# A change to a kernel

A Trainium2 kernel in raw Bass. Each change is traced through the code before it is run; then its result is given, and at the end why.

## The inputs

From the reference program:

~~~python
D_MODEL = 1024
BATCH = 1
SEQ = 256
DEPTH = 2
HGRN_HEADS = 4
HGRN_DIM = 128
HGRN_WIDTH = HGRN_HEADS * HGRN_DIM
RET_HEADS = 4
RET_DIM = 128
RET_WIDTH = RET_HEADS * RET_DIM
SWA_Q_HEADS = 8
SWA_KV_HEADS = 2
SWA_DIM = 64
SWA_Q_WIDTH = SWA_Q_HEADS * SWA_DIM
SWA_KV_WIDTH = SWA_KV_HEADS * SWA_DIM
WINDOW = 128
SWA_BLOCK = 128
N_BRANCHES = 3
CHUNK = 64
ROPE_THETA = 10000.0
N_MEM = 256
X_HEADS = 4
X_DIM = D_MODEL // X_HEADS
PEER_HEADS = 8
PEER_N_KEYS = 128
PEER_N_EXPERTS = PEER_N_KEYS * PEER_N_KEYS
PEER_TOPK = 16
PEER_QDIM = 256
PEER_HALF = PEER_QDIM // 2
PEER_TOK_BLOCK = 128
EPS = 1e-6
NEG_BIG = -1e30
TINY = 1e-30
IN_SIZES = (HGRN_WIDTH,) * 4 + (RET_WIDTH,) * 4 + (SWA_Q_WIDTH, SWA_KV_WIDTH, SWA_KV_WIDTH, N_BRANCHES * D_MODEL)
IN_COLS = int(sum(IN_SIZES))
IN_SPLITS = tuple(int(c) for c in np.cumsum(IN_SIZES)[:-1])
kernel_name = 'hybrid_hgrn2_retnet_swa_peer'
_drawn_inputs = setup_inputs
def setup_inputs(seed: int = 0) -> dict:
    key = jax.random.key(seed)
    ks = jax.random.split(key, 24)
    f32 = jnp.float32
    nrm = lambda k, shape, scale: jax.random.normal(k, shape, f32) * scale
    gain = lambda k, shape: 1.0 + 0.02 * jax.random.normal(k, shape, f32)
    offset = jax.random.randint(ks[2], (BATCH, 1), 0, 4096, dtype=jnp.int32)
    positions = offset + jnp.arange(SEQ, dtype=jnp.int32)[None, :]
    return {
        'x': nrm(ks[0], (BATCH, SEQ, D_MODEL), 1.0),
        'mem': nrm(ks[1], (BATCH, N_MEM, D_MODEL), 1.0),
        'positions': positions,
        'ln_mix': gain(ks[3], (DEPTH, D_MODEL)),
        'w_in': nrm(ks[4], (DEPTH, D_MODEL, IN_COLS), D_MODEL ** -0.5),
        'lb_param': nrm(ks[5], (DEPTH, HGRN_WIDTH), 1.0),
        'hgrn_norm': gain(ks[6], (DEPTH, HGRN_WIDTH)),
        'swa_sinks': nrm(ks[7], (DEPTH, SWA_Q_HEADS), 0.5),
        'w_br_hgrn': nrm(ks[8], (DEPTH, HGRN_WIDTH, D_MODEL), HGRN_WIDTH ** -0.5),
        'w_br_ret': nrm(ks[9], (DEPTH, RET_WIDTH, D_MODEL), RET_WIDTH ** -0.5),
        'w_br_swa': nrm(ks[10], (DEPTH, SWA_Q_WIDTH, D_MODEL), SWA_Q_WIDTH ** -0.5),
        'w_out': nrm(ks[11], (DEPTH, D_MODEL, D_MODEL), D_MODEL ** -0.5),
        'ln_xq': gain(ks[12], (DEPTH, D_MODEL)),
        'ln_xkv': gain(ks[13], (DEPTH, D_MODEL)),
        'w_xq': nrm(ks[14], (DEPTH, D_MODEL, D_MODEL), D_MODEL ** -0.5),
        'w_xk': nrm(ks[15], (DEPTH, D_MODEL, D_MODEL), D_MODEL ** -0.5),
        'w_xv': nrm(ks[16], (DEPTH, D_MODEL, D_MODEL), D_MODEL ** -0.5),
        'w_xo': nrm(ks[17], (DEPTH, D_MODEL, D_MODEL), D_MODEL ** -0.5),
        'ln_ffn': gain(ks[18], (DEPTH, D_MODEL)),
        'peer_wq': nrm(ks[19], (DEPTH, D_MODEL, PEER_HEADS * PEER_QDIM), D_MODEL ** -0.5),
        'peer_keys': nrm(ks[20], (DEPTH, 2, PEER_HEADS, PEER_N_KEYS, PEER_HALF), PEER_HALF ** -0.5),
        'peer_u': nrm(ks[21], (DEPTH, PEER_N_EXPERTS, D_MODEL), D_MODEL ** -0.5),
        'peer_v': nrm(ks[22], (DEPTH, PEER_N_EXPERTS, D_MODEL), PEER_HEADS ** -0.5),
        'ln_final': gain(ks[23], (D_MODEL,)),
    }
def setup_inputs(seed=0):
    import zlib
    import numpy as np
    out = dict(_drawn_inputs(seed))
    spreads = {}
    factors = {'swa_sinks': 4.165, 'ln_xq': 3.651, 'ln_xkv': 3.042, 'ln_final': 2.904}
    for name, (base, spread) in spreads.items():
        noise = np.random.default_rng([zlib.crc32(name.encode()), seed]).standard_normal(out[name].shape)
        drawn = base * np.exp(spread * noise) if base else spread * noise
        out[name] = jnp.asarray(drawn.astype(out[name].dtype))
    for name, factor in factors.items():
        out[name] = (out[name] * factor).astype(out[name].dtype)
    return out
~~~

## The kernel

This version passes the check below. Parts that the changes do not touch are left out, as marked.

~~~python
from contextlib import ExitStack
import numpy as np
import concourse.bass as bass
from concourse import mybir
ALU = mybir.AluOpType
ACT = mybir.ActivationFunctionType
AX = mybir.AxisListType
F32 = mybir.dt.float32
F32R = mybir.dt.float32r
BF16 = mybir.dt.bfloat16
I32 = mybir.dt.int32
U32 = mybir.dt.uint32
P = 128
D = 1024
KC = D // P
T = 256
# ... lines 17 to 21 left out
HEADS = 4
SWA_DIM = 64
N_MEM = 256
XH = 4
PH = 8
TOPK = 16
NK = 128
SLOTS = 4
AHEAD = 96
BATCH = 4
CHUNK = 16
CHUNKS = T // CHUNK
BATCHES = T // BATCH
GB = 8
PURE = 8
HEAD = 4
CANDS = HEAD * TOPK + (TOPK - HEAD) * HEAD
MIXED = 2
ALONE = PURE * SLOTS + 2
WOVEN = 28
TURN = 2 * AHEAD - NK
G_RQ, G_RK, G_RV, G_RG, G_SQ, G_SKV, G_HF, G_HQ, G_HI, G_HG = range(10)
G_GATE = 10
G_BR0, G_LATE, G_BR1, G_BR2 = 15, 16, 17, 18
G_BR = (G_BR0, G_BR1, G_BR2)
G_OUT, G_XK, G_XQ, G_XV, G_XO = 19, 21, 23, 25, 27
G_WQ = 29
G_AHEAD = 33
G_MAIN = G_AHEAD + AHEAD // SLOTS
N_MAIN = (NK - AHEAD) // 2
G_TAIL = G_MAIN + N_MAIN
N_TAIL = AHEAD // SLOTS
GROUPS = G_TAIL + N_TAIL
T_RQ, T_RV, T_RG, T_SQ, T_SKV, T_HF, T_HQ, T_HI, T_HG, T_GATE = 0, 8, 10, 14, 18, 20, 24, 28, 30, 34
T_LATE = 58
T_BR = (54, 62, 66)
T_OUT, T_XK, T_XQ, T_XV, T_XO, T_WQ, TILES = 70, 78, 86, 94, 98, 106, 122
P_RV, P_HI, P_XV, PAIRS = 0, 1, 2, 4
SQUARES = KC + KC + KC // 2
GATES_OF = (0, KC, 2 * KC)
LEVELS = (0, 1, 2, 4, 8, 16, 32, 64, 128)
def lay_constants():
    f = np.float32
    lin = np.arange(64, dtype=f) * (f(1) / f(63))
# ... lines 66 to 79 stand in the diff
    decay = np.zeros((P, HEADS, 3 * P))
    for h in range(HEADS):
        decay[:, h, 0:P] = np.where(t >= s, np.exp(gamma[h] * (t - s)), 0)
        decay[:, h, P:2 * P] = np.exp(gamma[h] * (t + P - s))
        decay[:, h, 2 * P:] = decay[:, h, 0:P]
    decay *= P ** -0.5
    level = np.zeros((P, 7, P), np.int32)
    for i, m in enumerate(LEVELS[1:8]):
        level[:, i] = (s // (2 * m) == t // (2 * m)) & ((s // m) % 2 == 0) & ((t // m) % 2 == 1)
    window = np.zeros((P, 3 * P), f)
    window[:, 0:P] = np.where(t <= s, 0, NEG_BIG)
# ... lines 91 to 97 stand in the diff
    ctx = ExitStack()
    with ctx:
        def sb(name, shape, dt=F32):
            return ctx.enter_context(nc.sbuf_tensor(name, shape, dt))
        sems = {}
        def sem(name):
            if name not in sems:
                sems[name] = ctx.enter_context(nc.semaphore(name))
            return sems[name]
        x = sb("x", [P, KC, T])
        ring = sb("ring", [P, SLOTS, D])
        w_hi = sb("w_hi", [P, SLOTS, D], F32R)
        w_lo = sb("w_lo", [P, SLOTS, D], F32R)
        h_r = sb("h_r", [P, 2, KC, T], F32R)
        with nc.sbuf_tensor("o_r", [P, 6144], F32R) as o_r:
            pass
        o_f = sb("o_f", [P, 6144])
        freq = sb("freq", [P, 2])
        ident = sb("ident", [P, P])
        iota = sb("iota", [P, P], BF16)
        iota_f = sb("iota_f", [P, P])
        ones = sb("ones", [P, P])
        zeros = sb("zeros", [P, P], BF16)
        smalls = sb("smalls", [P, DEPTH, 44])
        small = sb("small", [P, 44])
        gains = {"mix": 0, "xq": 8, "xkv": 16, "ffn": 24}
        hgain = small[:, 32:36]
        sink = small[:, 36:44]
        lower_all = sb("lower_all", [P, DEPTH, HEADS])
        low = sb("low", [P, HEADS])
        oml = sb("oml", [P, HEADS])
        eps_pair = sb("eps", [P, 2])
        eps, spare = eps_pair[:, 0:1], eps_pair[:, 1:2]
        rinv = sb("rinv", [P, T])
        minv = sb("minv", [P, N_MEM])
        negm = sb("negm", [P, 8])
        mx = sb("mx", [P, 8])
        rsum = sb("rsum", [P, 8])
        esink = sb("esink", [P, 8])
        with nc.sbuf_tensor("arena_r", [P, 27392], F32R) as arena_r:
            pass
        arena = sb("arena", [P, 27392])
        def part(at, *shape, dt=F32, of=arena):
            n = int(np.prod(shape)) // (2 if dt is BF16 else 1)
            v = of[:, at:at + n]
            if of is arena and dt is not F32:
                v = v.bitcast(dt)
            if len(shape) == 1:
                return v
            names = "abcd"[:len(shape)]
            return v.rearrange(f"p ({' '.join(names)}) -> p {' '.join(names)}",
                               **{k: n for k, n in zip(names, shape)})
        rq = part(0, HEADS, T)
        rk = part(1024, HEADS, T)
        rtmp = part(2048, HEADS, T)
        st = part(3072, HEADS, 3 * P)
        rv = part(4608, NT, 512)
        rg = part(5632, HEADS, T)
        rgs = part(6656, HEADS, T)
        hf = part(7680, HEADS, T)
        hq = part(8704, HEADS, T)
        hi = part(9728, NT, 512)
        hg = part(10752, HEADS, T)
        wqk = part(11776, 5, T)
        wv = part(14336, NT, P)
        gates = part(14592, 24, T)
        sv_cols = part(20480, T)
        decay = part(20736, HEADS, 3 * P)
        level_mask = part(22272, 7, P, dt=I32)
        window = part(23168, 3 * P)
        cosb = part(23552, 2, T)
        sinb = part(24064, 2, T)
# ... lines 170 to 176 stand in the diff
        cum = part(4608, 4 * T)
        kin = part(5632, 4 * T)
        hgs = rgs
        qin = part(13056, 4 * T)
        left = part(0, 4 * T)
        right = part(1024, 4 * T)
        span = part(2048, 4 * T)
        small_f = part(8704, 4 * T)
        hgo = part(2048, HEADS, T)
        square = part(14592, KC, T)
        h = part(16640, KC, T)
        xq = part(0, KC, T)
        xp = part(2048, 8, N_MEM)
        xpt = part(4096, XH, 2, T)
        mem = part(24832, KC, N_MEM)
        kT = part(11776, KC, N_MEM)
        xv = part(18688, NT, D)
        keys = part(20736, 2 * PH, NK)
        actv = part(0, AHEAD, T)
        kscore = part(10240, 2, NT, SLOTS, NK)
        pq = part(14336, 2 * SLOTS, T)
        cand = part(16640, PH, CANDS)
        candw = part(17536, PH, CANDS)
        hot = part(18688, P, TOPK)
        place = part(20736, 3, P)
        cidx = part(21760, PH, TOPK, dt=U32)
        cij = part(21888, 2, P, dt=U32)
        cbest = part(22272, NT, PH, TOPK)
        gsum = part(22528, NT, PH)
        work = part(22784, NT, SLOTS, NK)
        best = part(23808, NT, PH, 2, TOPK)
        idx = part(24320, NT, PH, 2, TOPK, dt=U32)
        sel = part(22784, NT, 3, P)
        col2 = part(26624, T)
        w_head_r = part(26880, T, of=arena_r)
        one1 = part(5120, 2, BATCH, P, of=o_r)
        one2 = part(24576, 2, BATCH, 2, P, of=arena_r)
        stage = part(1024, 2, NK, CHUNK, of=o_f)
        gate_tiles = part(1024, 2, CHUNKS, GB, CHUNK, of=o_f)
        y_rows = part(0, NT, D)
# ... lines 217 to 228 left out
        bank = ctx.enter_context(nc.psum_tensor("banks", [P, 8, 512], F32))
# ... lines 230 to 245 left out
        def pview(b, banks, pattern, **k):
            return bank[:, b:b + banks, :].rearrange("p b n -> p (b n)").rearrange(pattern, **k)
# ... lines 248 to 253 left out
        def table_out(parity):
            return pview(6 - 4 * parity, 2, "p (t u b) -> p t u b", t=BATCH, u=2)
# ... lines 256 to 258 left out
        def bc(ap, axis, n):
            s = list(ap.shape)
            s.insert(axis, n)
            return ap.unsqueeze(axis).to_broadcast(s)
# ... lines 263 to 268 left out
        def _(sp):
# ... lines 270 to 278 left out
            for dst, src in ((freq[:, :], a["c_freq"]), (ident[:, :], a["c_ident"]), (iota_f[:, :], a["c_iota"])):
                sp.dma_start(dst, src).then_inc(sem("consts"), 16)
# ... lines 281 to 285 left out
            for l in range(DEPTH):
# ... lines 287 to 322 left out
                if l + 1 == DEPTH:
                    sp.dma_start(gfin, a["gfin"].partition_broadcast(P).rearrange("p a d -> p (a d)")
# ... lines 325 to 346 left out
        def _(pe):
            pe.wait_ge(sem("setup_dve"), 1)
            for n in range(24):
                pe.matmul(bank[:, 1, :], zeros[:, :], bc(zeros[:, :], 1, 4), start=True, stop=True)
# ... lines 351 to 353 left out
            def rms_sums(src, chunks, ready, at, out):
                pe.wait_ge(ready, at)
                for k in range(chunks):
                    m = pe.matmul(out, ones[:, :], src[:, k, :], start=(k == 0), stop=(k == chunks - 1))
# ... lines 358 to 373 left out
            for l in range(DEPTH):
                def ev(name, n=1, per=1):
                    pe.wait_ge(sem(name), l * per + n)
# ... lines 377 to 382 left out
                def all_free(n):
                    pe.wait_ge(sem("bank_free"), l * TILES + n + 2)
# ... lines 385 to 390 left out
                def feature_tile(g, s, n, src, norm=None, pairs=None, parts=None):
                    wait_tile(g, s)
                    bank_free(n)
                    for k in range(KC):
# ... lines 395 to 397 left out
                            ev(parts, k + 1, KC)
                        if pairs and k % 2 == 0:
                            ev(pairs, k // 2 + 1, KC // 2)
                        m = product3(tile_out(s), weights(s, k), [v[:, k, :] for v in src], k == 0, k == KC - 1)
                    m.then_inc(sem(f"slot{s}_used"), 1)
                def wide_tile(g, s, n, src, pairs=None):
                    wait_tile(g, s)
                    bank_free(n)
                    for k in range(KC):
                        if pairs and k % 2 == 0:
                            ev(pairs, k // 2 + 1, KC // 2)
                        hi, lo = weights(s, k)
                        pe.matmul(wide_out(s), hi, src[:, :, k, :], start=(k == 0), stop=False)
                        m = pe.matmul(tile_out(s), lo, src[:, 0, k, :], start=False, stop=(k == KC - 1))
                    m.then_inc(sem(f"slot{s}_used"), 1)
                def token_group(g, n, src):
                    for s in range(SLOTS):
                        wait_tile(g, s)
                        for t in range(NT):
                            if s == 0:
                                bank_free(n + t)
                            for c in range(2):
                                k = 2 * s + c
                                m = product3(bank[:, 4 + t, :], [v[:, k, t * P:(t + 1) * P] for v in src],
                                             [w[:, s, c * 512:(c + 1) * 512] for w in (w_hi, w_lo)], k == 0, k == KC - 1)
                            if t:
                                m.then_inc(sem(f"slot{s}_used"), 1)
                            elif s == SLOTS - 1:
                                m.then_inc(sem("token_half"), 1)
                def group(g, n, tile, src):
                    for s in range(SLOTS):
                        tile(g, s, n + s, src)
                def groups(g0, count, n0, tile, src):
                    settle()
                    with pe.Fori(0, count) as i:
                        group(g0 + i, n0 + i * SLOTS, tile, src)
                settle()
                for t in range(2 * SLOTS):
                    feature_tile(G_RQ + t // SLOTS, t % SLOTS, T_RQ + t, u_r, parts=None if t else "u_ready")
                    if t == 0:
# ... lines 438 to 450 stand in the diff
                for hd in range(HEADS):
                    pe.matmul(bank[:, hd, 0:2 * P], rk[:, hd, 0:P], rq[:, hd, :], start=True, stop=True)
                    m = pe.matmul(bank[:, hd, 2 * P:3 * P], rk[:, hd, P:T], rq[:, hd, P:T], start=True, stop=True)
                m.then_inc(sem("ret_scored"), 1)
                group(G_SQ, T_SQ, feature_tile, hr)
                for s in range(2):
                    feature_tile(G_SKV, s, T_SKV + s, hr)
                for s in range(2, SLOTS):
                    wait_tile(G_SKV, s)
                    pe.sem_inc(sem(f"slot{s}_used"), 1)
                def weighted(values, out0):
                    for hd in range(HEADS):
                        o = pview(out0, 2, "p (h t) -> p h t", h=HEADS)[:, hd, :]
                        v = values[:, :, hd * P:(hd + 1) * P]
                        pe.matmul(o[:, 0:P], v[:, 0, :], st[:, hd, 0:P], start=True, stop=True)
                        pe.matmul(o[:, P:T], v[:, 0, :], st[:, hd, P:2 * P], start=True, stop=False)
                        m = pe.matmul(o[:, P:T], v[:, 1, :], st[:, hd, 2 * P:3 * P], start=False, stop=True)
                    return m
# ... lines 469 to 478 stand in the diff
                group(G_HF, T_HF, feature_tile, hr)
                ev("win_roped")
                ev("ret_squared")
                for j in range(2):
                    m = pe.matmul(bank[:, j, :], ones[:, :], rtmp[:, 2 * j:2 * j + 2, :], start=True, stop=True)
                m.then_inc(sem("ret_normsum"), 1)
                group(G_HQ, T_HQ, feature_tile, hr)
                def window_scores(half):
                    p0 = half * SWA_DIM
                    for j in range(4):
                        q = wqk[p0:p0 + SWA_DIM, j, :]
                        k = wqk[p0:p0 + SWA_DIM, 4, :]
                        pe.matmul(bank[:, j, 0:P], q[:, 0:P], k[:, 0:P], start=True, stop=True)
                        m = pe.matmul(bank[:, j, P:3 * P], q[:, P:T], k, start=True, stop=True)
                    m.then_inc(sem("win_scored"), 1)
                def window_turn(half):
                    ev("win_probs", half + 1, 2)
                    for j in range(4):
                        for n in range(3):
                            m = pe.transpose(bank[:, j, n * P:(n + 1) * P], wp[:, j, n * P:(n + 1) * P], ident[:, :])
                    m.then_inc(sem("win_turned"), 1)
                def window_values(half):
                    ev("win_turned_out", half + 1, 2)
                    p0 = half * SWA_DIM
                    o = pview(6, 2, "p (h t) -> p h t", h=4)
                    for j in range(4):
                        v = wv[:, :, p0:p0 + SWA_DIM]
                        pe.matmul(o[p0:p0 + SWA_DIM, j, 0:P], v[:, 0, :], wpt[:, j, 0:P], start=True, stop=True)
                        pe.matmul(o[p0:p0 + SWA_DIM, j, P:T], v[:, 0, :], wpt[:, j, P:2 * P], start=True, stop=False)
                        m = pe.matmul(o[p0:p0 + SWA_DIM, j, P:T], v[:, 1, :], wpt[:, j, 2 * P:3 * P],
                                      start=False, stop=True)
                    m.then_inc(sem("win_summed"), 1)
                ev("ret_rooted")
                ev("sv_out")
                window_scores(0)
                token_group(G_HI, T_HI, hr)
                ev("ret_out")
                if l == 0:
                    rms_sums(square, KC, sem("mem_squared"), 1, bank[:, 6, 0:T]).then_inc(sem("mem_summed"), 1)
                feature_tile(G_HG, 0, T_HG, hr)
# ... lines 519 to 532 left out
                def level(i, left=left, right=right):
                    ev("level_ready", i + 1, 9)
                    for j in range(HEADS * NT):
                        m = pe.matmul(pview(0, 2, "p (j t) -> p j t", j=8)[:, j, :], left[:, j * P:(j + 1) * P],
# ... lines 537 to 544 left out
                level(0, kin, qin)
                for q in range(12):
                    feature_tile(G_GATE + 2 + q // SLOTS, q % SLOTS, T_GATE + 8 + q, hr)
                    if q % 3:
                        i = q // 3 * 2 + q % 3
                        if i < 8:
                            level(i)
                        else:
                            level_across()
                def branch_group(b):
                    all_free(T_BR[b])
# ... lines 556 to 568 left out
                all_free(T_LATE)
# ... lines 570 to 587 left out
                for hd in range(XH):
                    all_free(T_XQ + 2 * hd + 2)
# ... lines 590 to 604 left out
                for k in range(KC):
                    if k in (0, 4):
                        all_free(T_XO - 2 if k == 0 else T_XO)
# ... lines 608 to 689 left out
                for b in range(4):
                    pe.matmul(bank[:, b, :], zeros[:, :], bc(zeros[:, :], 1, 4), start=True, stop=True)
# ... lines 692 to 696 left out
                def down(g, s, n, parity):
                    wait_tile(g, s)
                    pe.wait_ge(sem("gated"), l * NK + n + 1)
                    for t in range(NT):
                        for u, v in ((0, 0), (1, 0), (0, 1)):
                            for half in range(2):
                                m = pe.matmul(bank[:, 2 * t + half, :], gated_r[v][:, parity, t * P:(t + 1) * P],
                                              (w_hi, w_lo)[u][:, s, half * 512:(half + 1) * 512],
# ... lines 705 to 726 left out
        def _(act):
            def high_part(g, s):
                loaded(act, g, s)
                act.activation(w_hi[:, s, :], ring[:, s, :], ACT.Copy).then_inc(sem(f"high{s}"), 1)
            act.sem_inc(sem("bank_free"), 2)
            act.sem_inc(sem("up_free"), 2)
            act.sem_inc(sem("keys_out"), 2)
            act.sem_inc(sem("keys_read"), 2)
            act.sem_inc(sem("spread_free"), 2)
            for parity in range(2):
                act.sem_inc(sem(f"gates_kept{parity}"), 16)
            act.wait_ge(sem("lb_shifted"), 1)
            act.activation(lbp, lower_all[:, :, :], ACT.Exp).then_inc(sem("lb_exp"), 1)
            act.activation(spare[:, :], eps[:, :], ACT.Sqrt)
            def squares(b):
                act.activation(square[:, 2 * b:2 * b + 2, :], x[:, 2 * b:2 * b + 2, :], ACT.Square
                               ).then_inc(sem("squared"), 1)
            def unscaled_high(b, gain):
                for k in (2 * b, 2 * b + 1):
                    act.activation(u_r[0][:, k, :], x[:, k, :], ACT.Copy, scale=gain[:, k:k + 1]).then_inc(sem("u_high"), 1)
            high_part(0, 0)
            act.wait_ge(sem("small_loaded"), 16)
            for b in range(KC // 2):
                act.wait_ge(sem(f"x{2 * b}_loaded"), 16)
                unscaled_high(b, smalls[:, 0, 0:KC])
                if b:
                    squares(b - 1)
            high_part(0, 1)
            squares(KC // 2 - 1)
            high_part(0, 2)
            def take_root(n, b=6):
                act.wait_ge(sem("summed"), n + 1)
                act.activation(rinv[:, :], bank[:, b, 0:T], ACT.Sqrt, bias=eps[:, :], scale=1.0 / D
                               ).then_inc(sem("rooted"), 1)
            for l in range(DEPTH):
                def ev(name, n=1, per=1):
                    act.wait_ge(sem(name), l * per + n)
                def copied(n):
                    act.wait_ge(sem("bank_free"), l * TILES + n + 2)
                def split_next(g, s):
                    used(act, l * GROUPS + g, s)
                    high_part(l * GROUPS + g + 1, s)
                def parts(src, dst, made, at, per, done):
                    ev(made, at, per)
# ... lines 771 to 778 stand in the diff
                    split_next(G_RQ + t // SLOTS, t % SLOTS)
                    if t < SLOTS:
                        pair_high(0, t)
                    if t == SLOTS:
                        for dst, src in ((decay, a["c_decay"]), (level_mask, a["c_level"]), (window, a["c_window"])):
                            act.dma_start(dst, src).then_inc(sem("tables"), 16)
                        act.dma_start(mem, a["mem"]).then_inc(sem("mem_loaded"), 16)
                def evac(g, s, dst):
                    used(act, l * GROUPS + g, s)
                    act.activation(dst, tile_out(s).rearrange("p (a t) -> p a t", a=dst.shape[1]), ACT.Copy
                                   ).then_inc(sem("bank_free"), 1)
                    high_part(l * GROUPS + g + 1, s)
                def evac_low(g, s, dst):
                    used(act, l * GROUPS + g, s)
                    act.activation(dst, wide_out(s)[:, 1:2, :], ACT.Copy).then_inc(sem("low_out"), 1)
                    high_part(l * GROUPS + g + 1, s)
                def evac_group(g, out, n0=0):
                    for s in range(SLOTS):
                        evac(g, s, out(n0 + s))
                def evac_groups(g0, count, out):
                    with act.Fori(0, count) as i:
                        evac_group(g0 + i, out, i * SLOTS)
                def pass_group(g):
                    for s in range(SLOTS):
                        split_next(g, s)
                def by_feature(dst):
                    return lambda n: dst[:, bass.ds(n, 1), :]
                def token_half(t, g, n, dst):
                    if t == 0:
                        ev("token_half", n + 1, PAIRS)
                    else:
                        used(act, l * GROUPS + g, SLOTS - 1)
                    act.activation(dst(t), bank[:, 4 + t, :], ACT.Copy).then_inc(sem("bank_free"), 1)
                    if t:
                        high_part(l * GROUPS + g + 1, SLOTS - 1)
                def token_halves(g, n, dst):
                    for t in range(NT):
                        token_half(t, g, n, dst)
                ev("angles", 2, 4)
                act.activation(sinb[:, 0, :], sinb[:, 0, :], ACT.Sin).then_inc(sem("trig"), 1)
                act.activation(cosb[:, 0, :], cosb[:, 0, :], ACT.Sin).then_inc(sem("trig"), 1)
# ... lines 820 to 824 left out
                act.activation(sinb[:, 1, :], sinb[:, 1, :], ACT.Sin).then_inc(sem("trig"), 1)
                act.activation(cosb[:, 1, :], cosb[:, 1, :], ACT.Sin).then_inc(sem("trig"), 1)
                copied(T_SQ)
                act.activation(rgs, rg, ACT.Sigmoid).then_inc(sem("ret_sig"), 1)
                evac_group(G_SQ, by_feature(wqk))
                evac(G_SKV, 0, sv_cols.rearrange("p (a t) -> p a t", a=1))
                evac(G_SKV, 1, wqk[:, 4:5, :])
# ... lines 832 to 834 left out
                ro = pview(6, 2, "p (h t) -> p h t", h=HEADS)
# ... lines 836 to 840 left out
                act.activation(rrms, pview(0, 2, "p (h t) -> p h t", h=HEADS), ACT.Sqrt, bias=eps[:, :],
                               scale=1.0 / P).then_inc(sem("ret_rooted"), 1)
                evac_group(G_HQ, by_feature(hq))
                def window_exp(half, heads=range(4)):
                    ev("win_max", half + 1, 2)
                    for j in heads:
                        for t, (c0, c1) in enumerate(((0, P), (P, 3 * P))):
# ... lines 848 to 852 left out
                def window_turned(half):
                    ev("win_turned", half + 1, 2)
                    act.activation(wpt, bank[:, 0:4, 0:3 * P], ACT.Copy).then_inc(sem("win_turned_out"), 1)
                def window_out(half):
                    ev("win_summed", half + 1, 2)
                    p0 = half * SWA_DIM
                    act.activation(branch_r[0][p0:p0 + SWA_DIM, 1, :, :],
                                   pview(6, 2, "p (h t) -> p h t", h=4)[p0:p0 + SWA_DIM], ACT.Copy
# ... lines 861 to 874 left out
                for n, (dst, src, scale) in enumerate(((cum, hf, 1.0), (kin, hf, -1.0), (qin, hq, 1.0))):
                    act.activation(dst, src.rearrange("p h t -> p (h t)"), ACT.Sigmoid, scale=scale
# ... lines 877 to 1098 left out
                def y_out(t, half):
                    act.activation(y_rows[:, t, half * 512:(half + 1) * 512], bank[:, 2 * t + half, :], ACT.Copy
                                   ).then_inc(sem(f"y_out{t}{half}"), 1)
# ... lines 1102 to 1129 left out
        def _(dve):
            chained = [0]
            def link(ins):
                chained[0] += 1
                ins.then_inc(sem("setup_chain"), 1)
                dve.wait_ge(sem("setup_chain"), chained[0])
            dve.memset(eps[:, :], EPS)
            dve.memset(zeros[:, :], 0.0)
# ... lines 1138 to 1186 left out
            for l in range(DEPTH):
                def link(ins):
                    chained[0] += 1
                    ins.then_inc(sem("chain"), 1)
                    dve.wait_ge(sem("chain"), chained[0])
                def ev(name, n=1, per=1):
                    dve.wait_ge(sem(name), l * per + n)
# ... lines 1194 to 1197 left out
                def low_of(dst, src, hi, high, at, per, done):
                    ev(high, at, per)
                    dve.tensor_tensor(dst, src, hi, ALU.subtract).then_inc(sem(done), 1)
# ... lines 1201 to 1205 left out
                c2 = float(np.float32(two_pi - c1).view(np.uint32).__and__(np.uint32(0xFFFFF000)).view(np.float32))
                c3 = float(np.float32(two_pi - c1 - c2))
                magic = 1.5 * 2.0 ** 23
                pi = float(np.nextafter(np.float32(np.pi), np.float32(0)))
                def angle(n, dst, quarter):
                    link(dve.tensor_scalar(turn, ang, 1 / two_pi, quarter, ALU.mult, ALU.add))
                    link(dve.tensor_scalar(turn, turn, magic, None, ALU.add))
                    link(dve.tensor_scalar(turn, turn, magic, None, ALU.subtract))
                    link(dve.scalar_tensor_tensor(red, turn, -c1, ang, ALU.mult, ALU.add))
                    link(dve.scalar_tensor_tensor(red, turn, -c2, red, ALU.mult, ALU.add))
                    link(dve.scalar_tensor_tensor(red, turn, -c3, red, ALU.mult, ALU.add))
                    link(dve.tensor_scalar(red_p, red, quarter * two_pi, pi, ALU.add, ALU.min))
                    dve.tensor_scalar(dst[:, n, :], red_p, -pi, None, ALU.max).then_inc(sem("angles"), 1)
                    ev("angles", 2 * n + (1 if quarter == 0 else 2), 4)
                def scaled_evac(g, s, dst):
                    used(dve, l * GROUPS + g, s)
                    dve.tensor_tensor(dst, tile_out(s), rinv[:, :], ALU.mult).then_inc(sem("bank_free"), 1)
                def first_evac(t):
                    scaled_evac(G_RQ + t // SLOTS, t % SLOTS, part(0, 2 * HEADS, T)[:, t, :])
                def scaled_pair(b, gain):
                    for c in range(2):
                        k = 2 * b + c
                        ins = dve.scalar_tensor_tensor(pair_of(b)[:, c, :], x[:, k, :], gain[:, k:k + 1], rinv_p,
                                                       ALU.mult, ALU.mult)
                    ins.then_inc(sem("p_made"), 1)
                def pair_low(n, b):
                    low_of(hr[1][:, 2 * b:2 * b + 2, :], pair_of(b), hr[0][:, 2 * b:2 * b + 2, :], "p_high",
                           n * SLOTS + b + 1, 3 * SLOTS, "p_ready")
                invert(l * 3)
                first_evac(0)
                link(dve.tensor_copy(rinv_p, rinv[:, :]))
                scaled_pair(0, gain["mix"])
                low_whole(l * GROUPS, 3)
                first_evac(1)
                scaled_pair(1, gain["mix"])
                first_evac(2)
                pair_low(0, 0)
                scaled_pair(2, gain["mix"])
                first_evac(3)
                pair_low(0, 1)
# ... lines 1246 to 1252 stand in the diff
                pair_low(0, 3)
                angle(0, sinb, 0.0)
# ... lines 1255 to 1270 stand in the diff
                ev("ret_sig")
                link(dve.tensor_tensor(rgs, rgs, rg, ALU.mult))
                ev("ret_scored")
                out_of_banks(T_SQ)
# ... lines 1275 to 1283 stand in the diff
                dve.tensor_tensor(rrms, rrms, rgs, ALU.mult).then_inc(sem("ret_out"), 1)
                low_of(branch_r[1][:, 0, :, :], rrms, branch_r[0][:, 0, :, :], "branch_high", 1, 4, "branch_low")
                mx2 = mx[:, :].rearrange("p (j t) -> p j t", t=2)
                def window_low(half):
                    p0 = half * SWA_DIM
                    low_of(branch_r[1][p0:p0 + SWA_DIM, 1, :, :],
                           pview(6, 2, "p (h t) -> p h t", h=4)[p0:p0 + SWA_DIM],
                           branch_r[0][p0:p0 + SWA_DIM, 1, :, :], "branch_high", 2 + half, 4, "branch_low")
                def window_softmax(half, between=None):
                    ev("win_scored", half + 1, 2)
                    link(dve.scalar_tensor_tensor(wp, bank[:, 0:4, 0:3 * P], SWA_DIM ** -0.5, bc(window, 1, 4),
                                                  ALU.mult, ALU.add))
                    link(dve.tensor_reduce(mx2[:, :, 0], wp[:, :, 0:P], AX.X, ALU.max))
                    link(dve.tensor_reduce(mx2[:, :, 1], wp[:, :, P:3 * P], AX.X, ALU.max))
                    sk = bc(sink[:, half * 4:half * 4 + 4], 2, 2)
                    link(dve.tensor_tensor(mx2, mx2, sk, ALU.max))
                    link(dve.tensor_tensor(esink[:, :].rearrange("p (j t) -> p j t", t=2), sk, mx2, ALU.subtract))
                    dve.tensor_scalar(negm[:, :], mx[:, :], -1.0, None, ALU.mult).then_inc(sem("win_max"), 1)
                    if between:
                        between()
                    ev("win_exp", 9 * (half + 1), 18)
                    link(dve.tensor_tensor(rsum[:, :], rsum[:, :], esink[:, :], ALU.add))
                    link(dve.reciprocal(rsum[:, :], rsum[:, :]))
                    rs2 = rsum[:, :].rearrange("p (j t) -> p j t", t=2)
                    link(dve.tensor_tensor(wp[:, :, 0:P], wp[:, :, 0:P], bc(rs2[:, :, 0], 2, P), ALU.mult))
                    dve.tensor_tensor(wp[:, :, P:3 * P], wp[:, :, P:3 * P], bc(rs2[:, :, 1], 2, 2 * P), ALU.mult
                                      ).then_inc(sem("win_probs"), 1)
                window_softmax(0)
                ev("hgrn_sig", 3, 4)
                c3d = cum.rearrange("p (h t) -> p h t", h=HEADS)
                k3d = kin.rearrange("p (h t) -> p h t", h=HEADS)
                for hd in range(HEADS):
                    dve.tensor_scalar(c3d[:, hd, :], c3d[:, hd, :], oml[:, hd:hd + 1], low[:, hd:hd + 1],
                                      ALU.mult, ALU.add)
                    link(dve.tensor_scalar(k3d[:, hd, :], k3d[:, hd, :], oml[:, hd:hd + 1], None, ALU.mult))
                link(dve.tensor_scalar(cum, cum, TINY, None, ALU.max))
                link(dve.scalar_tensor_tensor(qin, hq.rearrange("p h t -> p (h t)"), P ** -0.5, qin, ALU.mult, ALU.mult))
                link(dve.tensor_scalar(small_f, cum, 2.0 ** -40, 2.0 ** 60, ALU.is_lt, ALU.mult))
                dve.scalar_tensor_tensor(cum, small_f, 1.0, cum, ALU.max, ALU.mult).then_inc(sem("forget"), 1)
                dve.sem_inc(sem("level_ready"), 1)
                def log_sums():
# ... lines 1325 to 1328 left out
                scored = pview(0, 2, "p (h n t) -> p h n t", h=HEADS, n=2)
                def halves(v, m):
                    return v.rearrange("p (b s m) -> p b s m", s=2, m=m)
                def span_of(m):
                    c = halves(cum, m)
                    dve.tensor_tensor(halves(span, m)[:, :, 0, :], bc(c[:, :, 0, m - 1], 2, m), c[:, :, 0, :],
                                      ALU.subtract).then_inc(sem("span_ready"), 1)
                def take_level(i):
                    ev("level_scored", i + 1, 9)
                    if i == 0:
                        return dve.tensor_tensor(st2, scored, bc(bc(ident[:, :], 1, 2), 1, HEADS), ALU.mult)
                    settle()
                    return dve.copy_predicated(st2, bc(bc(level_mask[:, i - 1, :], 1, 2), 1, HEADS), scored)
# ... lines 1342 to 1351 left out
                for i, m in enumerate(LEVELS):
# ... lines 1353 to 1361 left out
                    if i < 8:
                        c = halves(cum, m)
                        link(dve.tensor_tensor(c[:, :, 1, :], c[:, :, 1, :], bc(c[:, :, 0, m - 1], 2, m), ALU.add))
# ... lines 1365 to 1369 left out
                def gate_branch(b, tiles=range(SLOTS)):
                    g0 = GATES_OF[b]
                    ev("gates_ready", b + 1, 3)
                    for s in tiles:
# ... lines 1374 to 1390 left out
                for hd in range(HEADS):
                    ins = dve.tensor_scalar(hgs[:, hd, :], hgs[:, hd, :], hgain[:, hd:hd + 1], None, ALU.mult)
                link(ins)
                ev("hgrn_squared")
                summed = pview(6, 2, "p (h t) -> p h t", h=HEADS)
# ... lines 1396 to 1402 left out
                dve.tensor_tensor(hgo, summed, bc(rinv[:, :], 1, HEADS), ALU.mult).then_inc(sem("hgrn_out"), 1)
# ... lines 1404 to 1429 left out
                def add_low(n, dst):
                    ev("low_out", n + 1, 2 * KC)
                    k = n % KC
                    dve.tensor_tensor(dst[:, k, :], tile_out(k), dst[:, k, :], ALU.add).then_inc(sem("bank_free"), 1)
# ... lines 1434 to 1457 left out
                dve.tensor_tensor(xp, xp, bc(rsum[:, :], 2, N_MEM), ALU.mult).then_inc(sem("x_probs"), 1)
# ... lines 1459 to 1513 left out
                for t in range(NT):
                    dve.tensor_copy(idx_p, idx[:, t])
                    link(dve.tensor_copy(best_p, best[:, t]))
                    for c0, i0, i1, j1 in ((0, 0, HEAD, TOPK), (HEAD * TOPK, HEAD, TOPK, HEAD)):
                        ins = dve.tensor_tensor(
                            cand[:, :, c0:c0 + (i1 - i0) * j1].rearrange("p h (i j) -> p h i j", j=j1),
                            bc(best_p[:, :, 0, i0:i1], 3, j1), bc(best[:, t, :, 1, 0:j1], 2, i1 - i0), ALU.add)
                    link(ins)
# ... lines 1522 to 1524 left out
                    dve.tensor_tensor(cbest[:, t], cbest[:, t], bc(top, 2, TOPK), ALU.subtract
# ... lines 1526 to 1539 left out
                    for side in range(2):
                        link(dve.tensor_tensor(hot, bc(place[:, side, :], 2, TOPK), bc(iota_p, 1, P), ALU.is_equal))
                        hot4 = hot.rearrange("p (h k) i -> p h k i", h=PH)
                        link(dve.tensor_tensor(hot4, hot4, bc(idx_p[:, :, side, :], 2, TOPK), ALU.mult))
                        link(dve.tensor_reduce(sel[:, t, side, :], hot, AX.X, ALU.add))
                        if t == NT - 1:
# ... lines 1546 to 1549 left out
                            dve.tensor_tensor(sel[:, side, 2, :].rearrange("p (h k) -> p h k", h=PH), cbest[:, side],
                                              bc(top_p[:, side * PH:(side + 1) * PH], 2, TOPK), ALU.mult).then_inc(sem("selected"), 1)
                def one_hots(i, j, parity):
                    dve.wait_ge(sem("spread"), l * BATCHES + i * (BATCHES // MIXED) + j + 1)
                    dve.tensor_tensor(one1[:, parity], bc(iota_f[:, :], 1, BATCH),
                                      bc(bank[:, bass.ds(i, 1), j * BATCH:(j + 1) * BATCH].rearrange("p a t -> p (a t)"), 2, P),
                                      ALU.is_equal)
                    for t in range(BATCH):
                        at = bass.ds(i * P + j * BATCH + t, 1)
                        ins = dve.scalar_tensor_tensor(one2[:, parity, t], bc(iota_f[:, :], 1, 2), col2[:, at],
# ... lines 1560 to 1562 left out
                    ins.then_inc(sem("hot_ready"), 1)
# ... lines 1564 to 1646 left out
                if l + 1 == DEPTH:
                    dve.wait_ge(sem("gfin_loaded"), 16)
                    for t in range(NT):
                        dve.wait_ge(sem("row_rooted"), t + 1)
                        link(dve.reciprocal(mx[:, t:t + 1], mx[:, t:t + 1]))
                        for half in range(2):
                            cols = slice(half * 512, half * 512 + 512)
                            dve.scalar_tensor_tensor(y_rows[:, t, cols], bank[:, 2 * t + half, :], mx[:, t:t + 1], gfin[:, cols],
# ... lines 1655 to 1678 left out
def kernel(x, mem, positions, ln_mix, w_in, lb_param, hgrn_norm, swa_sinks, w_br_hgrn, w_br_ret, w_br_swa, w_out,
# ... lines 1680 to 1686 left out
    def tiles(w):
# ... lines 1688 to 1693 left out
    pair = np.concatenate([np.r_[j * SWA_DIM:(j + 1) * SWA_DIM, (j + 4) * SWA_DIM:(j + 5) * SWA_DIM] for j in range(4)])
    for l in range(DEPTH):
# ... lines 1696 to 1699 left out
        hq, hf, hi, hg, rq, rk, rv, rg, sq, sk, sv, gl = np.split(w, np.cumsum([512] * 9 + [P, P]), axis=1)
        gl = np.roll(gl, -D, axis=1)
        late = (GATES_OF[2] + SLOTS) * P
        for g, part in ((G_RQ, rq), (G_RK, rk), (G_RG, rg), (G_SQ, sq[:, pair]), (G_HF, hf), (G_HQ, hq),
                        (G_HG, hg), (G_GATE, gl[:, :late]), (G_LATE, gl[:, late:]), (G_XK, w_xk[l]), (G_OUT, w_out[l]),
                        (G_XQ, w_xq[l]), (G_XO, w_xo[l]), (G_WQ, peer_wq[l])):
            put(g, tiles(np.asarray(part)))
        for g, part in ((G_RV, rv), (G_HI, hi), (G_XV, w_xv[l])):
            put(g, token_tiles(np.asarray(part)))
        for s, part in enumerate((sv, sk, sk, sk)):
            put(G_SKV, tiles(part), s)
        for b, part in enumerate((w_br_ret[l], np.asarray(w_br_swa[l])[pair], w_br_hgrn[l])):
            t = tiles(np.asarray(part)).reshape(4, 2, P, 512).transpose(0, 2, 1, 3).reshape(4, P, D)
# ... lines 1713 to 1721 left out
    small = np.concatenate(
        [by_chunk(v) for v in (ln_mix, ln_xq, ln_xkv, ln_ffn, hgrn_norm)]
        + [np.broadcast_to(np.asarray(swa_sinks)[:, None, :], (DEPTH, P, 8))], axis=2)
    arrays = {
        "x": np.ascontiguousarray(np.asarray(x)[0].reshape(T, KC, P).transpose(2, 1, 0)),
        "mem": np.ascontiguousarray(np.asarray(mem)[0].reshape(N_MEM, KC, P).transpose(2, 1, 0)),
        "pos": np.asarray(positions),
# ... lines 1729 to 1744 left out
~~~

## The check

Each version is built for the chip and then run in the instruction-level simulator with its race detector on. The run must end, and the outputs must be finite and agree with the reference within bounds. A version can fail by a data race, a semaphore race, a deadlock, NaN or inf, wrong values, a read of memory that it has not written, or a refusal by the build. The simulator fills memory that was never written with NaN and refuses most reads of bytes that still belong to an earlier tile.

## Change 1, to the kernel above

~~~diff
--- before.py
+++ after.py
@@ -66,14 +66,7 @@
     lin[-1] = 1
     ret = (10000.0 ** (-lin.astype(np.float64))).astype(f)
     swa = (10000.0 ** (-np.arange(0, SWA_DIM, 2) / SWA_DIM)).astype(f)
-    freq = np.stack([np.tile(ret, 2), np.tile(swa, 4)], 1)
-    def rotation(dim):
-        r = np.zeros((P, P), f)
-        for p in range(P):
-            half = (p % dim) < dim // 2
-            r[p + dim // 2 if half else p - dim // 2, p] = -1.0 if half else 1.0
-        return r
-    rot = np.stack([rotation(P), rotation(SWA_DIM)], 1)
+    freq = np.stack([np.concatenate([ret, -ret]), np.tile(np.concatenate([swa, -swa]), 2)], 1).astype(f)
     s = np.arange(P)[:, None]
     t = np.arange(P)[None, :]
     gamma = np.log(1.0 - 2.0 ** (-5.0 - np.arange(HEADS)))
@@ -91,7 +84,7 @@
     window[:, P:2 * P] = np.where(t > s, 0, NEG_BIG)
     window[:, 2 * P:] = window[:, 0:P]
     return {
-        "c_freq": freq, "c_rot": rot, "c_decay": decay.astype(f), "c_level": level, "c_window": window,
+        "c_freq": freq, "c_decay": decay.astype(f), "c_level": level, "c_window": window,
         "c_ident": np.eye(P, dtype=f), "c_iota": np.broadcast_to(np.arange(P, dtype=f), (P, P)).copy(),
     }
 def build(nc, a):
@@ -170,7 +163,6 @@
         ang = part(2304, T)
         red = part(2816, T)
         posi = part(2816, T, dt=I32)
-        rot = part(24576, 2, P)
         rrms = rq
         wp = st
         wpt = part(0, 4, 3 * P)
@@ -438,13 +430,6 @@
                         folded_pairs(l) if l else rms_pairs(0, 0)
                         pe.wait_ge(sem("consts"), N_CONST)
                 ev("p_ready", SLOTS, 3 * SLOTS)
-                ev("rope_tables", 32, 32)
-                for n, src in enumerate((rq, rk)):
-                    for j in range(2):
-                        all_free(T_RQ + (HEADS if n == 0 else HEADS + 2 * j + 2))
-                        m = pe.matmul(bank[:, 2 * n + j, :], rot[:, 0, :], src[:, 2 * j:2 * j + 2, :],
-                                      start=True, stop=True)
-                    m.then_inc(sem("ret_rotated"), 1)
                 token_group(G_RV, T_RV, hr)
                 group(G_RG, T_RG, feature_tile, hr)
                 ev("ret_roped")
@@ -469,10 +454,6 @@
                 ev("ret_decayed")
                 weighted(rv, 6).then_inc(sem("ret_summed"), 1)
                 all_free(T_HF)
-                for j in range(2):
-                    pe.matmul(bank[:, j, :], rot[:, 1, :], wqk[:, 2 * j:2 * j + 2, :], start=True, stop=True)
-                pe.matmul(bank[:, 2, 0:T], rot[:, 1, :], wqk[:, 4, :], start=True, stop=True
-                          ).then_inc(sem("win_rotated"), 1)
                 for t in range(NT):
                     m = pe.transpose(bank[:, 3, t * P:(t + 1) * P], sv_cols[:, t * P:(t + 1) * P], ident[:, :])
                 m.then_inc(sem("sv_turned"), 1)
@@ -771,8 +752,8 @@
                     act.activation(dst, src, ACT.Copy).then_inc(sem(done), 1)
                 def pair_high(n, b):
                     parts(pair_of(b), hr[0][:, 2 * b:2 * b + 2, :], "p_made", n * SLOTS + b + 1, 3 * SLOTS, "p_high")
-                for dst, src in ((posi, a["pos"].partition_broadcast(P).rearrange("p a t -> p (a t)")), (rot, a["c_rot"])):
-                    act.dma_start(dst, src).then_inc(sem("rope_tables"), 16)
+                act.dma_start(posi, a["pos"].partition_broadcast(P).rearrange("p a t -> p (a t)")
+                              ).then_inc(sem("pos_loaded"), 16)
                 split_next(-1, 3)
                 take_root(l * 3, 0)
                 for t in range(2 * SLOTS):
@@ -1246,7 +1227,7 @@
                 scaled_pair(3, gain["mix"])
                 first_evac(4)
                 pair_low(0, 2)
-                ev("rope_tables", 32, 32)
+                ev("pos_loaded", 16, 16)
                 link(dve.tensor_copy(posf, posi))
                 link(dve.tensor_scalar(ang, posf, freq[:, 0:1], None, ALU.mult))
                 first_evac(5)
@@ -1255,16 +1236,19 @@
                 first_evac(6)
                 first_evac(7)
                 angle(0, cosb, 0.25)
-                def rope(dst, rotated, n, tiles):
-                    link(dve.tensor_tensor(rotated, rotated, bc(sinb[:, n, :], 1, tiles), ALU.mult))
+                def rope(dst, rotated, n, tiles, dim):
+                    half = dim // 2
+                    for p0 in range(0, P, half):
+                        p1 = p0 + half if p0 % dim == 0 else p0 - half
+                        ins = dve.tensor_tensor(rotated[p0:p0 + half], dst[p1:p1 + half],
+                                                bc(sinb[p1:p1 + half, n, :], 1, tiles), ALU.mult)
+                    link(ins)
                     link(dve.tensor_tensor(dst, dst, bc(cosb[:, n, :], 1, tiles), ALU.mult))
                     return dve.tensor_tensor(dst, dst, rotated, ALU.add)
                 out_of_banks(T_RV)
                 ev("trig", 2, 4)
-                ev("ret_rotated", 1, 2)
-                link(rope(rq, pview(0, 2, "p (h t) -> p h t", h=HEADS), 0, HEADS))
-                ev("ret_rotated", 2, 2)
-                rope(rk, pview(2, 2, "p (h t) -> p h t", h=HEADS), 0, HEADS).then_inc(sem("ret_roped"), 1)
+                link(rope(rq, pview(0, 2, "p (h t) -> p h t", h=HEADS), 0, HEADS, P))
+                rope(rk, pview(2, 2, "p (h t) -> p h t", h=HEADS), 0, HEADS, P).then_inc(sem("ret_roped"), 1)
                 link(dve.tensor_scalar(ang, posf, freq[:, 1:2], None, ALU.mult))
                 angle(1, sinb, 0.0)
                 angle(1, cosb, 0.25)
@@ -1275,9 +1259,8 @@
                 ev("tables", 48, 48)
                 dve.tensor_tensor(st, bank[:, 0:4, 0:3 * P], decay, ALU.mult).then_inc(sem("ret_decayed"), 1)
                 out_of_banks(T_HF)
-                ev("win_rotated")
                 ev("trig", 4, 4)
-                rope(wqk, pview(0, 3, "p (h t) -> p h t", h=6)[:, 0:5, :], 1, 5).then_inc(sem("win_roped"), 1)
+                rope(wqk, pview(0, 3, "p (h t) -> p h t", h=6)[:, 0:5, :], 1, 5, SWA_DIM).then_inc(sem("win_roped"), 1)
                 ev("ret_rooted")
                 link(dve.reciprocal(rrms, rrms))
                 link(dve.tensor_tensor(rrms, rrms, pview(6, 2, "p (h t) -> p h t", h=HEADS), ALU.mult))
~~~

### Trace

1. Hunks in order.
   - Constants: `freq` gets a negated second half; `rotation`, `rot` and `c_rot` go.
   - Buffers: the `rot` view at 24576 goes.
   - PE, first block: the wait on `rope_tables`, the `all_free` waits and the rotation matmuls into banks 0 to 3 with `ret_rotated` go.
   - PE, second block: the matmuls into banks 0 to 2 with `win_rotated` go.
   - ACT: two DMAs on `rope_tables` become one on `pos_loaded`.
   - DVE: the wait becomes `ev("pos_loaded", 16, 16)`.
   - DVE `rope`: it fills `rotated` in PSUM from `dst` and `sinb` by partition blocks; the waits on `ret_rotated` and `win_rotated` go.

2. Shapes of `freq`. `ret` has 64 entries, so `[ret, -ret]` has 128. `swa` has 32, `[swa, -swa]` has 64, and tiling twice gives 128. The stack is [128, 2], which fits `sb("freq", [P, 2])`, and the cast gives fp32.

3. Does the sign agree with the old matrix? A matmul gives `lhsT.T @ rhs`. Old `rot[p + half, p] = -1` for a first-half p gave -src[p + half], and a second-half p gave +src[p - half]; both were then multiplied by a positive sin.
   - New, dim 128: p0 = 0 has p1 = 64, so rows 0..63 get dst[64..127] times sinb[64..127], which is sin(-a) = -sin a. p0 = 64 has 64 % 128 != 0, so p1 = 0, giving dst[0..63] times +sin a.
   - Dim 64, half 32: p0 = 0, 32, 64, 96 give p1 = 32, 0, 96, 64. Rows 32..63 and 96..127 hold -sin; the other two blocks hold +sin.
   Every block matches the old value.

4. Does the range reduction bear negative angles? `turn` is rounded by adding and subtracting 1.5 * 2^23, which works for both signs. `red` is then bounded by `ALU.min` with pi and a max with -pi. The cosine branch adds a quarter to the turn and later to `red`, so it yields cos(-a) = cos(a). The sine stays odd.

5. Operand legality of the new `tensor_tensor`. The inputs `dst[p1:p1+half]` and `sinb[p1:p1+half]` are fp32 in SBUF with the same start partition. The Trainium skill's Vector engine page ties its hang to two SBUF inputs that start in different quadrants; these share one. The output starts at another quadrant and lies in PSUM, which that page's held model treats as a timing matter. It is a 4-byte write, so the PSUM write rule is met. `bc` turns [half, 256] into [half, tiles, 256], equal to the other shapes (4 or 5 tiles). The closing add reads only one PSUM tensor, `rotated`.

6. Are banks 0 to 3 free for the first `rope`? `bank_free` starts at 2 and `all_free(n)` waits for n + 2. Token tiles use `bank[:, 4 + t, :]`, and gate feature tiles run between `level` matmuls into banks 0 and 1. The definition of `tile_out` is left out. The old program issued `G_RV` and `G_RG` straight after the rotations, before `ret_roped`, so the same products could already run beside DVE's use of banks 0 to 3. `take_root(l * 3, 0)` reads bank 0, but DVE's `invert(l * 3)` and the first evacuation consume its result long before. No PE instruction between `ev("p_ready", SLOTS, 3 * SLOTS)` and `ev("ret_roped")` names banks 0 to 3 in the printed part.

7. Is `rq` complete when `rope` reads other partitions of it? It is written by DVE in `first_evac(0..3)`, and `rk` in `first_evac(4..7)`, each raising `bank_free`. `out_of_banks(T_RV)` stands before the rope; its body is left out, though its name and argument match `all_free(8)`, l * 122 + 10. In addition, `angle(0, cosb, 0.25)` comes after `first_evac(7)` and waits on completions of later DVE instructions at every step. `sinb[:, 0]` and `cosb[:, 0]` are covered by `ev("trig", 2, 4)`.

8. Inside `rope`: two (dim 128) or four (dim 64) writes go to disjoint partitions, and `link(ins)` waits on the last. The earlier ones are on the same in-order DVE queue, the shape of the kernel's own `for hd` loops that link only the last. Then `dst * cosb` overwrites `dst` after all the reads, is linked, and the add follows. The first rope is itself linked. The second uses banks 2 and 3 and raises `ret_roped`; PE scores overwrite banks 0 to 3 only after that.

9. The window rope: the removed `ev("win_rotated")` carried more than rotation. PE had waited on `ret_decayed` first. Now DVE reads banks 0 to 3 into `st`, then writes banks 0 to 2 with no wait on that read's completion; `out_of_banks(T_HF)` and `ev("trig", 4, 4)` do not name it. Is this a race? It is a write after a read on one engine. The skill calls the ScalarE and VectorE queues strict FIFO, and says that a next Vector op does not start until the pipe empties of the former, so its inputs have been taken. Its warning covers read-after-write staleness, and nothing here reads `st` or the written banks unlinked. The hazard is ordered by the engine; how strictly the race detector counts it is the remaining risk.

10. Other engines at that moment. PE transposes `sv_cols` into bank 3 after `ev("ret_decayed")`; the rope covers 5 * 256 = 1280 columns, that is banks 0, 1 and half of 2. `weighted(rv, 6)` uses banks 6 and 7. PE's next writes to banks 0 and 1, the norm sums, follow `ev("win_roped")`. `wqk` tiles 0 to 4 come from ACT evacuations numbered 14 to 17 and 19, all below `T_HF` = 20.

11. Semaphores. `pos_loaded` gains 16 per layer: DVE waits for 16, then 32. The former pair gave 32 per layer. No printed waiter on `rope_tables`, `ret_rotated` or `win_rotated` remains. PE's first token group still has `ev("p_ready", ...)` and `bank_free`. Nothing printed still reads `rot`, and no new buffer takes its place.

12. Forecast: a pass is expected. Values match block by block, and PSUM banks have no second engine in them. The riskiest new access is DVE's write of banks 0 to 2 after its own read for `st`; the same-queue order of `dve.tensor_tensor(st, bank[:, 0:4, 0:3 * P], decay, ALU.mult)` before `rope(wqk, ...)` closes it. If it fails, a reported race there is the likeliest form.

Verdict before the run: it passes the check (chance of passing: 81 in 100).

### Result

The version failed with a data race.

~~~text
RaceCondition: Single-core race (core 0)
WRITE(banks) without proper synchronization with prior op READ(banks) which is DVE instruction #99, but this WRITE is only synchronized with DVE instructions through #98.
Prior Instruction I-14981 : DVE TensorTensor wait:S[tables]>=48 out=[dt.float32@arena_set+3072:[[27392, 128], [1, 1536]]] in=[dt.float32@banks_set:[[4096, 128], [512, 4], [1, 384]], dt.float32@arena_set+20736:[[27392, 128], [1, 1536]]] op=AluOpType.mult  update:S[ret_decayed]++1
Current Instruction I-14984 : DVE TensorTensor wait:S[trig]>=4 out=[dt.float32@banks_set:[[4096, 32], [1, 1280]]] in=[dt.float32@arena_set+888320:[[27392, 32], [1, 1280]], dt.float32@arena_set+900864:[[27392, 32], [0, 5], [1, 256]]] op=AluOpType.mult 
~~~

## Trying a fix

Step 9 found this pair: DVE #99, `I-14981`, reads the banks into `st`; `I-14984`, the window `rope`, writes them, synchronized only through #98. Removing `ev("win_rotated")` set it off. A repair needs DVE to wait for `ret_decayed`, which #99 already raises, before that `rope`.

~~~diff
--- before.py
+++ after.py
@@ -1260,4 +1260,5 @@
                 dve.tensor_tensor(st, bank[:, 0:4, 0:3 * P], decay, ALU.mult).then_inc(sem("ret_decayed"), 1)
                 out_of_banks(T_HF)
+                ev("ret_decayed")
                 ev("trig", 4, 4)
                 rope(wqk, pview(0, 3, "p (h t) -> p h t", h=6)[:, 0:5, :], 1, 5, SWA_DIM).then_inc(sem("win_roped"), 1)
~~~

`ret_decayed` rises once per layer on the instruction that reads the banks, so a wait for l + 1 orders that read before the window `rope` writes, and it cannot deadlock because the producer is earlier on DVE. Inside `rope`, each later dependency is linked. The remaining risk is a fault hidden behind this one, such as an access to `wqk` that rests on the left-out body of `out_of_banks`. A pass is likely. Chance of passing: 86 in 100.

The patched version passed the check.

The passing run confirms that `ev("ret_decayed")` orders the `st` read before the window `rope`, and no second fault showed. It cures the fault for the check, though the patched version was not run on a chip. The change stays whole: no rotation matmul returns. The pair was already ordered on a chip by the held model, as explained below, so the added wait answers only the checker. Another DVE wait that covers that read's completion would serve as well as one on `ret_decayed`. The printed code shows no other place to mend.

## Why change 1 failed

The deciding rule comes from the message: the checker wants a wait that covers the earlier read, even on one engine. Before the change, PE's `ev("ret_decayed")` ahead of the rotation matmuls carried it to DVE through `win_rotated`. On a chip, by the held model of the Trainium skill's Vector engine page, the `rope` starts after the read finishes: the first SBUF input moves from quadrant 0 (`decay`) to quadrant 1.

On a chip. Only the checker objects to this; by the code and the pages no harm to the result on a chip follows (not run).

The trace in hindsight. Step 9 found the exact pair and the lost wait, then closed it: "The hazard is ordered by the engine". It let queue order and the emptied pipe stand in for a wait, left the checker's view as a "remaining risk", and left out the Vector engine page's warning that a next op that is not held starts earlier. Step 5 named that page's held model, but the quadrant argument, which could have supported the chip, was never made for this pair.

Its "nothing here reads `st` or the written banks unlinked" speaks of reads after a write. The reported pair is a write after the read of the banks for `st`, and no DVE wait covered that read.

The printed code showed the convention. In `rope`, `link(ins)` stands before `dst` is overwritten by the cosine product, which does not read `rotated`; at that place it guards the reads of `dst`. The `st` read incremented `ret_decayed`, and no printed DVE line waited on it.

Step 12 repeated the error by naming same-queue order as the closing line, although it did rank this race as the likeliest failure. The block-by-block signs of step 3 and the shapes of step 2 hold.

To carry over. When a change removes a round trip through another engine, check which completion waits it carried for two instructions of the same engine. In raw code under this race detector, a DVE overwrite of bytes that DVE has just read needs a wait covering that read, directly or through another engine that has waited for it, or an explicit drain; queue order alone does not count.
